# A change to a kernel

A Trainium2 kernel in raw Bass for eight cores. Each change is traced through the code before it is run; then its result is given, and at the end why.

## The reference

~~~python
import jax, jax.numpy as jnp
from jax import lax
import numpy as np
D_MODEL = 2048
BATCH = 8
SEQ = 2048
DEPTH = 1
HEAD_DIM = 128
N_HEADS_SB = 8
N_HEADS_FOX = 8
D_SB = N_HEADS_SB * HEAD_DIM
D_FOX = N_HEADS_FOX * HEAD_DIM
D_FF = -(-8 * D_MODEL // (3 * 256)) * 256
Q_BLOCK = 128
RMS_EPS = 1e-6
SPLIT_SIZES = (D_SB, D_SB, D_SB, D_FOX, D_FOX, D_FOX, N_HEADS_FOX, D_MODEL, D_MODEL)
SPLIT_POINTS = (D_SB, 2 * D_SB, 3 * D_SB,
                3 * D_SB + D_FOX, 3 * D_SB + 2 * D_FOX, 3 * D_SB + 3 * D_FOX,
                3 * D_SB + 3 * D_FOX + N_HEADS_FOX,
                3 * D_SB + 3 * D_FOX + N_HEADS_FOX + D_MODEL)
D_IN = 3 * D_SB + 3 * D_FOX + N_HEADS_FOX + 2 * D_MODEL
kernel_name = "hybrid_stickbreak_forgetting_gated_block"
def rms_norm(x, g):
    xf = x.astype(jnp.float32)
    y = xf * lax.rsqrt(jnp.mean(xf * xf, axis=-1, keepdims=True) + RMS_EPS)
    return (y * g.astype(jnp.float32)).astype(x.dtype)
def split_heads(t, n_heads):
    b, s, _ = t.shape
    return t.reshape(b, s, n_heads, HEAD_DIM).transpose(0, 2, 1, 3)
def merge_heads(t):
    b, h, s, d = t.shape
    return t.transpose(0, 2, 1, 3).reshape(b, s, h * d)
def stick_breaking_block(q_blk, k, v, q_start):
    tq, tk = q_blk.shape[2], k.shape[2]
    z = jnp.einsum("bhqd,bhkd->bhqk", q_blk, k).astype(jnp.float32) * (HEAD_DIM ** -0.5)
    t_idx = q_start + jnp.arange(tq)[:, None]
    s_idx = jnp.arange(tk)[None, :]
    mask = s_idx < t_idx
    log_keep = jnp.where(mask, jax.nn.log_sigmoid(-z), 0.0)
    between = lax.cumsum(log_keep, axis=3, reverse=True) - log_keep
    w = jnp.where(mask, jnp.exp(jax.nn.log_sigmoid(z) + between), 0.0)
    return jnp.einsum("bhqk,bhkd->bhqd", w.astype(v.dtype), v)
def forgetting_block(q_blk, k, v, cum_q, cum_k, q_start):
    tq, tk = q_blk.shape[2], k.shape[2]
    logits = jnp.einsum("bhqd,bhkd->bhqk", q_blk, k).astype(jnp.float32) * (HEAD_DIM ** -0.5)
    logits = logits + cum_q[..., :, None] - cum_k[..., None, :]
    t_idx = q_start + jnp.arange(tq)[:, None]
    s_idx = jnp.arange(tk)[None, :]
    logits = jnp.where(s_idx <= t_idx, logits, -jnp.inf)
    p = jax.nn.softmax(logits, axis=-1)
    return jnp.einsum("bhqk,bhkd->bhqd", p.astype(v.dtype), v)
def token_mixer(u, w_in, b_forget, w_branch_sb, w_branch_fox, w_out):
    s = u.shape[1]
    proj = u @ w_in
    q_sb, k_sb, v_sb, q_fx, k_fx, v_fx, f_logit, g_sb, g_fx = jnp.split(proj, SPLIT_POINTS, axis=-1)
    q_sb, k_sb, v_sb = (split_heads(t, N_HEADS_SB) for t in (q_sb, k_sb, v_sb))
    q_fx, k_fx, v_fx = (split_heads(t, N_HEADS_FOX) for t in (q_fx, k_fx, v_fx))
    log_f = jax.nn.log_sigmoid((f_logit + b_forget).astype(jnp.float32))
    cum = lax.cumsum(log_f.transpose(0, 2, 1), axis=2)
    outs_sb, outs_fx = [], []
    for i in range(s // Q_BLOCK):
        q0, q1 = i * Q_BLOCK, (i + 1) * Q_BLOCK
        outs_sb.append(stick_breaking_block(q_sb[:, :, q0:q1], k_sb[:, :, :q1], v_sb[:, :, :q1], q0))
        outs_fx.append(forgetting_block(q_fx[:, :, q0:q1], k_fx[:, :, :q1], v_fx[:, :, :q1],
                                        cum[:, :, q0:q1], cum[:, :, :q1], q0))
    o_sb = merge_heads(jnp.concatenate(outs_sb, axis=2))
    o_fx = merge_heads(jnp.concatenate(outs_fx, axis=2))
    merged = jax.nn.sigmoid(g_sb) * (o_sb @ w_branch_sb) + jax.nn.sigmoid(g_fx) * (o_fx @ w_branch_fox)
    return merged @ w_out
def swiglu(u, w_gate, w_up, w_down):
    return (jax.nn.silu(u @ w_gate) * (u @ w_up)) @ w_down
def setup_inputs(seed: int = 0) -> dict:
    key = jax.random.key(seed)
    ks = jax.random.split(key, 14)
    f32 = jnp.float32
    def dense(k, fan_in, fan_out):
        return jax.random.normal(k, (DEPTH, fan_in, fan_out), f32) * (fan_in ** -0.5)
    def gain(k):
        return 1.0 + 0.02 * jax.random.normal(k, (DEPTH, D_MODEL), f32)
    return {
        "x": jax.random.normal(ks[0], (BATCH, SEQ, D_MODEL), f32),
        "norm_mix_pre": gain(ks[1]),
        "norm_mix_post": gain(ks[2]),
        "w_in": dense(ks[3], D_MODEL, D_IN),
        "b_forget": 3.0 + 0.1 * jax.random.normal(ks[4], (DEPTH, N_HEADS_FOX), f32),
        "w_branch_sb": dense(ks[5], D_SB, D_MODEL),
        "w_branch_fox": dense(ks[6], D_FOX, D_MODEL),
        "w_out": dense(ks[7], D_MODEL, D_MODEL),
        "norm_ffn_pre": gain(ks[8]),
        "norm_ffn_post": gain(ks[9]),
        "w_ffn_gate": dense(ks[10], D_MODEL, D_FF),
        "w_ffn_up": dense(ks[11], D_MODEL, D_FF),
        "w_ffn_down": dense(ks[12], D_FF, D_MODEL),
    }
def reference(x, norm_mix_pre, norm_mix_post, w_in, b_forget, w_branch_sb, w_branch_fox, w_out,
              norm_ffn_pre, norm_ffn_post, w_ffn_gate, w_ffn_up, w_ffn_down):
    h = x
    for l in range(DEPTH):
        mix = token_mixer(rms_norm(h, norm_mix_pre[l]), w_in[l], b_forget[l],
                          w_branch_sb[l], w_branch_fox[l], w_out[l])
        h = h + rms_norm(mix, norm_mix_post[l])
        ff = swiglu(rms_norm(h, norm_ffn_pre[l]), w_ffn_gate[l], w_ffn_up[l], w_ffn_down[l])
        h = h + rms_norm(ff, norm_ffn_post[l])
    return h
~~~

## The kernel

This version passes the check below. Parts that the changes do not touch are left out, as marked.

~~~python
import numpy as np
import ml_dtypes
from contextlib import ExitStack
import concourse.bass as bass
import concourse.mybir as mybir
from concourse.bass_utils import run_bass_kernel_spmd
F32 = mybir.dt.float32
BF16 = mybir.dt.bfloat16
AF = mybir.ActivationFunctionType
ALU = mybir.AluOpType
D = 2048
S = 2048
NH = 8
DH = 128
DFF = 5632
DIN = 10248
KC = D // 128
FC = DFF // 128
NB = S // 128
NCH = S // 512
EPS = 1e-6
SCALE = DH ** -0.5
COL_F = 6144
COL_GSB = 6152
COL_GFX = 8200
EPOCH = 30000
class Res:
    __slots__ = ("name", "w", "rs")
    def __init__(self, name):
        self.name = name
        self.w = None
        self.rs = {}
class DSem:
    __slots__ = ("sem", "count")
    def __init__(self, sem):
        self.sem = sem
        self.count = 0
class Eng:
    def __init__(self, kb, name):
        self.kb = kb
        self.name = name
        self.sem = kb.new_sem("e_" + name)
        self.own_sems = {self.sem}
        self.count = 0
        self.waited = {}
        self.prog = []
    def wait(self, ev):
        sem, val = ev
        if self.waited.get(sem, 0) >= val:
            return
        self.prog.append(("w", sem, val))
        self.waited[sem] = val
    def tick(self):
        if self.count >= EPOCH:
            self.sem = self.kb.new_sem("e_" + self.name)
            self.own_sems.add(self.sem)
            self.count = 0
        self.count += 1
        return (self.sem, self.count)
# ... lines 60 to 72 left out
class KB:
    def __init__(self, nc, stack):
        self.nc = nc
        self.stack = stack
        self.nsem = 0
        self.pe = Eng(self, "pe")
        self.act = Eng(self, "act")
        self.dve = Eng(self, "dve")
        self.pool = Eng(self, "pool")
        self.sp = Eng(self, "sp")
    def new_sem(self, name):
        self.nsem += 1
        return self.stack.enter_context(self.nc.semaphore(f"{name}_{self.nsem}"))
    def dsem(self, name):
        return DSem(self.new_sem("d_" + name))
    @staticmethod
    def _deps(reads, writes):
        evs = []
        for r in reads:
            if r.w is not None:
                evs.append(r.w)
        for r in writes:
            if r.w is not None:
                evs.append(r.w)
            for s, v in r.rs.items():
                evs.append((s, v))
        return evs
    @staticmethod
    def _commit(ev, reads, writes):
        s, v = ev
        for r in reads:
            if r.rs.get(s, 0) < v:
                r.rs[s] = v
        for r in writes:
            r.w = ev
            r.rs = {}
    def op(self, E, meth, kw, reads=(), writes=()):
        return self.group(E, [(meth, kw)], reads, writes)
    def group(self, E, calls, reads=(), writes=()):
        for ev in self._deps(reads, writes):
            if E is self.pe and ev[0] in E.own_sems:
                continue
            E.wait(ev)
        ev = E.tick()
        E.prog.append(("o", list(calls), ev[0], 1))
        self._commit(ev, reads, writes)
        return ev
    def dma(self, Q, ds, out, in_, reads=(), writes=()):
        return self.dma_multi(Q, ds, [(out, in_)], reads, writes)
    def dma_multi(self, Q, ds, pairs, reads=(), writes=()):
        for ev in self._deps(reads, writes):
            Q.wait(ev)
        Q.prog.append(("o", [("dma_start", dict(out=o, in_=i)) for o, i in pairs], ds.sem, 16))
        ds.count += 16 * len(pairs)
        ev = (ds.sem, ds.count)
        self._commit(ev, reads, writes)
        return ev
class Alloc:
    BASE = 16512
    LIMIT = 16512 + 212736
    def __init__(self, nc):
        self.nc = nc
        self.top = self.BASE
        self.n = 0
        self.live = []
        self.dead = []
    def mark(self):
        return self.top
    def release(self, m):
        keep = []
        for it in self.live:
            (self.dead if it[0] >= m else keep).append(it)
        self.live = keep
        self.top = m
    def kill(self, res):
        keep = []
        for it in self.live:
            (self.dead if it[2] is res else keep).append(it)
        self.live = keep
    def register(self, off, end, res):
        for (o, e, r) in self.dead:
            if o < end and off < e:
                evs = list(r.rs.items())
                if r.w is not None:
                    evs.append(r.w)
                for s_, v in evs:
                    if res.rs.get(s_, 0) < v:
                        res.rs[s_] = v
        self.live.append((off, end, res))
    def alloc(self, name, shape, dtype):
        nbytes = int(np.prod(shape[1:])) * (2 if dtype == BF16 else 4)
        off = (self.top + 63) // 64 * 64
        assert off + nbytes <= self.LIMIT, f"SBUF overflow allocating {name}: {off + nbytes - self.LIMIT} over"
        self.top = off + nbytes
        self.last_off = off
        self.last_end = off + nbytes
        self.n += 1
        return self.nc.alloc_sbuf_tensor_at(f"{name}_{self.n}", shape, dtype, offset=off)
class Filler:
    def __init__(self, items, nticks):
        self.items = list(items)
        self.left = max(1, nticks)
        self.credit = 0.0
    def tick(self, w=1):
        if self.items:
            self.credit += len(self.items) * min(1.0, w / max(1, self.left))
        self.left -= w
        while self.credit >= 1.0 - 1e-9 and self.items:
            self.items.pop(0)()
            self.credit -= 1.0
    def burst(self, k):
        for _ in range(k):
            if self.items:
                self.items.pop(0)()
    def flush(self):
        while self.items:
            self.items.pop(0)()
class Slot:
    def __init__(self, kb, name, shape, dtype, dma=False):
        self.t = kb.al.alloc(name, shape, dtype)
        self.r = Res(name)
        kb.al.register(kb.al.last_off, kb.al.last_end, self.r)
        self.ds = kb.dsem(name) if dma else None
        self.kb = kb
        self.name = name
        self.off = kb.al.last_off
    def view(self, shape, dtype):
        kb = self.kb
        kb.al.n += 1
        return kb.nc.alloc_sbuf_tensor_at(f"{self.name}_v{kb.al.n}", shape, dtype, offset=self.off)
class WStream:
    def __init__(self, kb, stage, q):
        self.kb = kb
# ... lines 206 to 208 left out
        self.far = 1
        self.hold = False
        self.ce = kb.dve
        self.items = []
        self.at = []
        self.turn = 0
        self.nc = 0
        self.nu = 0
    def add(self, src, dst, own=False):
        self.items.append((src, dst, own))
    def queue(self, q):
        self.q = q
        for sl in self.stage:
            sl.ds = self.kb.dsem(sl.name)
    def load(self):
        sl = self.stage[self.turn % len(self.stage)]
        self.turn += 1
        src = self.items[len(self.at)][0]
        self.kb.dma(self.q, sl.ds, sl.t[:, :, :].rearrange("p a b -> p (a b)"),
                    src.rearrange("p a b -> p (a b)"), writes=[sl.r])
        self.at.append(sl)
    def pump(self):
        kb = self.kb
        while self.nc < len(self.items):
            src, dst, own = self.items[self.nc]
            if self.nc >= self.nu + (self.far if own else self.ahead):
                break
            if len(self.at) == self.nc:
                self.load()
            sl = self.at[self.nc]
            kb.op(self.ce, "tensor_copy", dict(out=dst.t[:, :, :].rearrange("p a b -> p (a b)"),
                                              in_=sl.t[:, :, :].rearrange("p a b -> p (a b)")),
                  reads=[sl.r], writes=[dst.r])
            self.nc += 1
        while not self.hold and len(self.at) < min(len(self.items), self.nc + len(self.stage)):
            self.load()
    def use(self):
        dst = self.items[self.nu][1]
        self.nu += 1
        self.pump()
        return dst
def build_nc(debug=None, upto=99):
    nc = bass.Bass("TRN2", target_bir_lowering=False)
    G = {}
    G["wqkv_t"] = nc.dram_tensor("wqkv_t", [48, 128, KC, 128], F32, kind="ExternalInput").ap()
    G["wf_t"] = nc.dram_tensor("wf_t", [128, KC, 8], F32, kind="ExternalInput").ap()
    G["wg_t"] = nc.dram_tensor("wg_t", [32, 128, KC, 128], F32, kind="ExternalInput").ap()
    G["wb_t"] = nc.dram_tensor("wb_t", [KC, 128, 2 * NH, 128], F32, kind="ExternalInput").ap()
    G["wo_t"] = nc.dram_tensor("wo_t", [16, 128, 4, 512], F32, kind="ExternalInput").ap()
    G["wfg_t"] = nc.dram_tensor("wfg_t", [FC, 128, KC, 128], F32, kind="ExternalInput").ap()
    G["wfu_t"] = nc.dram_tensor("wfu_t", [FC, 128, KC, 128], F32, kind="ExternalInput").ap()
    G["wfd_t"] = nc.dram_tensor("wfd_t", [44, 128, 4, 512], F32, kind="ExternalInput").ap()
    G["bf_d"] = nc.dram_tensor("bfg", [128, 128], F32, kind="ExternalInput").ap()
    G["cbf_d"] = nc.dram_tensor("cbf", [128, 3 * 128], BF16, kind="ExternalInput").ap()
    G["cf_d"] = nc.dram_tensor("cf32", [128, 4 * 128 + 1], F32, kind="ExternalInput").ap()
    G["x"] = nc.dram_tensor("x", [S, D], F32, kind="ExternalInput").ap()
    G["grow"] = nc.dram_tensor("grow", [4, 128, D], F32, kind="ExternalInput").ap()
    G["out"] = nc.dram_tensor("out", [S, D], F32, kind="ExternalOutput").ap()
    G["OTs"] = nc.dram_tensor("OTs", [2 * NH, DH, S], BF16).ap()
    G["Ls"] = nc.dram_tensor("Ls", [NH, NB, 128], F32).ap()
    G["mixs"] = nc.dram_tensor("mixs", [S, D], F32).ap()
    G["hs"] = nc.dram_tensor("hs", [S, D], F32).ap()
    G["u2s"] = nc.dram_tensor("u2s", [S, D], BF16).ap()
    G["ffs"] = nc.dram_tensor("ffs", [S, D], F32).ap()
    G["dbg"] = None
    if debug is not None:
        G["dbg"] = {k: nc.dram_tensor("dbg_" + k, shp, dt, kind="ExternalOutput").ap()
                    for k, (shp, dt) in debug.items()}
    with ExitStack() as top:
        arena = top.enter_context(nc.sbuf_tensor("arena", [128, 212736], mybir.dt.uint8))
        kb = KB(nc, top)
        kb.al = Alloc(nc)
        banks = []
        pairs = []
        for i in range(4):
            t = top.enter_context(nc.psum_tensor(f"ps{i}", [128, 1024], F32))
            rs = [Res(f"ps{i}_{j}") for j in range(2)]
            banks += [(t[:, j * 512:(j + 1) * 512], rs[j]) for j in range(2)]
            pairs.append((t, rs))
        _emit(nc, kb, banks, pairs, G, upto)
        with nc.Block() as block:
            @block.sync
            def _(e):
                kb.sp.replay(e)
            @block.tensor
            def _(e):
                kb.pe.replay(e)
            @block.scalar
            def _(e):
                kb.act.replay(e)
            @block.vector
            def _(e):
                kb.dve.replay(e)
            @block.gpsimd
            def _(e):
                kb.pool.replay(e)
    return nc
def _emit(nc, kb, banks, pairs, G, upto):
    PE, ACT, DVE, POOL, SP = kb.pe, kb.act, kb.dve, kb.pool, kb.sp
    al = kb.al
    wqkv_t, wf_t, wg_t, wb_t, wo_t = G["wqkv_t"], G["wf_t"], G["wg_t"], G["wb_t"], G["wo_t"]
    wfg_t, wfu_t, wfd_t = G["wfg_t"], G["wfu_t"], G["wfd_t"]
    bf_d, cbf_d, cf_d, out = G["bf_d"], G["cbf_d"], G["cf_d"], G["out"]
    OTs, mixs, hs, ffs, u2s, dbg = G["OTs"], G["mixs"], G["hs"], G["ffs"], G["u2s"], G["dbg"]
    xn, grow, Ls = G["x"], G["grow"], G["Ls"]
    final_events = []
    cbf = Slot(kb, "cbf", [128, 3 * 128], BF16, dma=True)
    cf = Slot(kb, "cf", [128, 4 * 128 + 1], F32, dma=True)
    bfg = Slot(kb, "bfg", [128, 128], F32, dma=True)
    kb.dma(SP, cbf.ds, cbf.t[:, :], cbf_d, writes=[cbf.r])
    def small_loads():
        kb.dma(SP, bfg.ds, bfg.t[:, :], bf_d, writes=[bfg.r])
        kb.dma(SP, wf32.ds, wf32.t[:, :, :], wf_t, writes=[wf32.r])
    kb.dma(SP, cf.ds, cf.t[:, :], cf_d, writes=[cf.r])
    msb_bf = cbf.t[:, 0:128]
    mfx_bf = cbf.t[:, 128:256]
    ident_bf = cbf.t[:, 256:384]
    tri_f = cf.t[:, 0:128]
    ones_f = cf.t[:, 128:256]
    pre_f = cf.t[:, 256:384]
    eps_f = cf.t[:, 512:513]
    ssum = Slot(kb, "ssum", [128, 64], F32)
    rst = Slot(kb, "rst", [128, 64], F32)
    wf32 = Slot(kb, "wf32", [128, KC, 8], F32, dma=True)
    wfb = Slot(kb, "wfb", [128, KC, 8], BF16)
    zf = Slot(kb, "zf", [128, 128], F32)
    za = Slot(kb, "za", [128, 128], F32)
    cumL = Slot(kb, "cumL", [128, 128], F32, dma=True)
    mx = Slot(kb, "mx", [128, 16], F32)
    wst = [Slot(kb, f"wst{i}", [128, KC, 128], F32, dma=True) for i in range(2)]
    wbf = [Slot(kb, f"wbf{i}", [128, KC, 128], BF16) for i in range(4)]
    mX = al.mark()
    WT0 = Slot(kb, "WT0", [128, 12, 512], BF16)
    Pr = Slot(kb, "Pr", [128, S], BF16)
    assert al.mark() - mX == KC * 128 * 8
    uTh = [Slot(kb, f"uT{i}", [128, KC, S // 2], BF16) for i in range(2)]
    uTr = [Res(f"uT_{i}") for i in range(NB)]
    uTr[0], uTr[8] = uTh[0].r, uTh[1].r
    for i in range(NB):
        if i % 8:
            kb.al.live.append((uTh[i // 8].off, uTh[i // 8].off + KC * S, uTr[i]))
    uTg = [Res(f"uTg_{i}") for i in range(NB)]
    for i in range(NB):
        kb.al.live.append((uTh[i // 8].off, uTh[i // 8].off + KC * S, uTg[i]))
    m_att = al.mark()
    def uTs(k, a, b):
        hf = a // 1024
        return uTh[hf].t[:, k, a - hf * 1024:b - hf * 1024]
    def dump(name, src_ap, src_res, dst_ap=None):
        if dbg is None or name not in dbg:
            return
        ds = kb.dsem("dbg" + name)
        ev = kb.dma(SP, ds, dbg[name] if dst_ap is None else dst_ap, src_ap, reads=[src_res])
        final_events.append(ev)
    def finish():
        for ev in final_events:
            SP.wait(ev)
    def mk_qkv(par):
        q_ = Slot(kb, f"qT{par}", [128, S], BF16)
        k_ = Slot(kb, f"kT{par}", [128, S], BF16)
        v_ = Slot(kb, f"V{par}", [128, NB, 128], BF16)
        return (q_, k_, v_)
    m_q = al.mark()
    al.top = al.LIMIT - 6 * S
# ... lines 373 to 375 left out
    NXS = 5
# ... lines 377 to 386 left out
    def xload(i):
        kb.dma(SP, xs[i % NXS].ds, xs[i % NXS].t[:, :], xn[i * 128:(i + 1) * 128, :], writes=[xs[i % NXS].r])
# ... lines 389 to 417 left out
    bF, rF = banks[4]
    def f_block(blk):
        calls = [("matmul", dict(out=bF[:, blk:128:NB], lhsT=uTs(k, blk * 128, (blk + 1) * 128),
                                 rhs=wfb.t[:, k, :], start=(k == 0), stop=(k == KC - 1))) for k in range(KC)]
        kb.group(PE, calls, reads=[uTr[blk], uTg[blk], wfb.r], writes=[rF])
    evq = []
    clock = {"t": 0, "row": 0, "step": 0, "defer": False}
    def run_evq(bank=None, before=1 << 30):
        for it in list(evq):
            if it[2] < before and (bank is None or it[0] == bank):
                evq.remove(it)
                it[1]()
    def take_bank(i):
        run_evq(bank=i)
        return banks[i]
    def defer(bank, fn):
        if clock["defer"]:
            evq.append((bank, fn, clock["step"]))
        else:
            fn()
    def copy_out(bank, dst, src, sc, wr):
        if clock["defer"]:
            evq.append((bank, lambda: kb.op(ACT, "activation", dict(out=dst, in_=src, func=AF.Copy, scale=sc), writes=wr),
                        clock["step"]))
        else:
            kb.op(DVE, "tensor_scalar", dict(out=dst, in0=src, scalar1=sc, scalar2=None, op0=ALU.mult), writes=wr)
    def at(off, *a, **kw):
        sv = al.top
        al.top = off
        sl = Slot(kb, *a, **kw)
        assert sl.off == off
        al.top = sv
        return sl
# ... lines 451 to 466 left out
        def g1_():
            i_ = cnt["p"] % 2
            bt, br_ = take_bank(i_)
            cnt["p"] += 1
            kb.op(PE, "matmul", dict(out=bt[:, 0:128], lhsT=zf.t[:, :], rhs=tri_f, start=True, stop=True),
                  reads=[zf.r, cf.r], writes=[br_])
            copy_out(i_, za.t[:, :], bt[:, 0:128], 1.0, [br_, za.r])
            gt["i"] = i_
        def g2_():
            run_evq(bank=gt["i"])
            i_ = cnt["p"] % 2
            bt, br_ = take_bank(i_)
            cnt["p"] += 1
            kb.op(PE, "matmul", dict(out=bt[:, 0:128], lhsT=pre_f, rhs=za.t[:, :], start=True, stop=True),
                  reads=[za.r, cf.r], writes=[br_])
            copy_out(i_, mx.t[:, 0:1], bt[:, 127:128], 1.0, [br_, mx.r])
            gt["i"] = i_
        def g3_():
            run_evq(bank=gt["i"])
            kb.op(DVE, "tensor_scalar", dict(out=cumL.t[:, :], in0=za.t[:, :], scalar1=mx.t[:, 0:1], scalar2=None,
                                             op0=ALU.add), reads=[za.r, mx.r], writes=[cumL.r])
            kb.dma(POOL, cumL.ds, Ls.rearrange("h b t -> (h b) t"), cumL.t[:, :], reads=[cumL.r], writes=[L_res])
# ... lines 489 to 491 left out
        qT, kT, V = qkv[par]
        got = {}
        def wsl(j):
            if w3 is not None:
                return w3[j]
            if j not in got:
                got[j] = ws.use()
            return got[j]
# ... lines 500 to 543 left out
        qT, kT, V = qkv[0]
        def qk(i, b, w, dst, sc):
            bt, br_ = banks[b]
            kb.group(PE, [("matmul", dict(out=bt[:, i % 4 * 128:(i % 4 + 1) * 128], lhsT=w.t[:, k, :],
                                          rhs=uTs(k, i * 128, (i + 1) * 128), start=(k == 0), stop=(k == KC - 1)))
                          for k in range(KC)], reads=[w.r, uTr[i], uTg[i]], writes=[br_])
            if i % 4 == 3:
                copy_out(b, dst.t[:, (i - 3) * 128:(i + 1) * 128], bt[:, :], sc, [br_, dst.r])
        def v(i):
            bt, br_ = banks[1]
            kb.group(PE, [("matmul", dict(out=bt[:, i % 4 * 128:(i % 4 + 1) * 128], lhsT=uTs(k, i * 128, (i + 1) * 128),
                                          rhs=w3[2].t[:, k, :], start=(k == 0), stop=(k == KC - 1)))
                          for k in range(KC)], reads=[w3[2].r, uTr[i], uTg[i]], writes=[br_])
            if i % 4 == 3:
                copy_out(1, V.t[:, i - 3:i + 1, :].rearrange("p a b -> p (a b)"), bt[:, :], 1.0, [br_, V.r])
# ... lines 559 to 579 left out
    fi = front_items([ws.use() for _ in range(3)])
    kb.op(POOL, "memset", dict(ap=Pr.t[:, :], constant=1.0), writes=[Pr.r])
    kb.op(DVE, "memset", dict(ap=rs1.t[:, 63:64], constant=1.0), writes=[rs1.r])
    kb.op(ACT, "activation", dict(out=rs1.t[:, 63:64], in_=rs1.t[:, 63:64], func=AF.Exp, scale=-0.5), writes=[rs1.r])
    FSEQ = {1: "K0 F0 K1 F1", 2: "Q0 Q1 K2 F2 Q2", 3: "V0 V1 V2 K3 F3 Q3"}
    todo = []
    for i in range(4, NB):
        todo += [f"{n_}{i}" for n_ in "KFQV"]
    todo = ["V3"] + todo
    front_block(0)
    for i in range(NB):
        if i + 1 < NB:
            front_block(i + 1)
        front_turn(i)
        if i == 0:
            kb.op(DVE, "tensor_copy", dict(out=wfb.t[:, :, :], in_=wf32.t[:, :, :]), reads=[wf32.r], writes=[wfb.r])
        if i == 11:
            ws.hold = False
            ws.pump()
        if i == 14:
            ws.ahead = 1
            ws.pump()
        if i < 4:
            its = FSEQ.get(i, "").split()
        else:
            m_ = todo.index(f"V{i}") + 1 - min(i - 3, 4)
            its = todo[:m_] if i < NB - 1 else list(todo)
            del todo[:len(its)]
        for it in list(its):
# ... lines 609 to 613 left out
    WT = [WT0, WT1]
    WTr = [[WT[e].r] + [Res(f"WT{e}_{r}") for r in range(1, 4)] for e in range(2)]
    for e in range(2):
        for r_ in WTr[e][1:]:
            kb.al.register(WT[e].off, WT[e].off + (12 + 4 * e) * 1024, r_)
    Wr = [Slot(kb, f"W{i}", [128, S], BF16, dma=True) for i in range(4)]
    WrH = [[w_.r, Res(f"W{i}h")] for i, w_ in enumerate(Wr)]
    for i, w_ in enumerate(Wr):
        kb.al.register(w_.off, w_.off + 2 * S, WrH[i][1])
    fx = {"past8": False, "Lhi": Slot(kb, "Lhi", [128, 1024], F32, dma=True),
          "Llo": [Slot(kb, f"Llo{i}", [128, 1024], F32, dma=True) for i in range(2)]}
    m_row = al.mark()
    g0_, gits = gate_items()
    g0_()
    ws.queue(POOL)
    ws.ahead = 2
    ws.pump()
    kp = [Slot(kb, f"kp{i}", [128, S], F32) for i in range(2)]
    def fox_setup():
        al.release(m_row)
        fx["lg"] = [Slot(kb, f"lg{i}", [128, S], F32) for i in range(2)]
    def loadL(h, part):
        if h >= NH:
            return
        sl = fx["Lhi"] if part else fx["Llo"][h % 2]
        src = Ls[h:h + 1, 8 * part:8 * part + 8, :].rearrange("h b t -> h (b t)").broadcast_to([128, 1024])
        kb.dma(POOL, sl.ds, sl.t[:, :], src, reads=[L_res], writes=[sl.r])
    pieces = []
    for hx in range(2 * NH):
        for i in range(NB - 1, -1, -1):
            n = 128 * (i + 1)
            if n > 1024:
                pieces.append((hx, i, 1024, n, False))
                pieces.append((hx, i, 0, 1024, True))
            else:
                pieces.append((hx, i, 0, n, True))
    G_ = len(pieces)
    zp = [pairs[1], pairs[2]]
    pvq = []
    late = []
    LAG = 6500
    def Zp(g):
        hx, i, a, b, last = pieces[g]
        qT, kT, V = qkv[hx % 2]
        t, rs = zp[g % 2]
        calls = []
        for cc in range(a, b, 512):
            e = min(cc + 512, b)
            dg = e == 128 * (i + 1)
            calls.append(("matmul", dict(out=t[:, cc - a:e - a], lhsT=qT.t[:, i * 128:(i + 1) * 128], rhs=kT.t[:, cc:e],
                                         start=True, stop=True)))
            if dg:
                calls.append(("matmul", dict(out=t[:, e - 128 - a:e - a], lhsT=ident_bf, rhs=msb_bf if hx < NH else mfx_bf,
                                             start=False, stop=True, skip_group_check=True)))
        kb.group(PE, calls, reads=[qT.r, kT.r, cbf.r], writes=rs)
    def turn(hx, i, row):
        c, r = divmod(i, 4)
        e = c % 2
        while any(p[2] == e for p in pvq):
            pvq.pop(0)[1]()
        w, ds = Wr[row % 4], Wr[row % 4].ds
        rd, wr = WrH[row % 4], [WTr[e][r]]
        for ev in kb._deps(rd, wr):
            SP.wait(ev)
        SP.prog.append(("o", [("dma_start_transpose", dict(out=WT[e].t[:, 0:i + 1, r * 128:(r + 1) * 128],
                                                           in_=w.t[:, 0:(i + 1) * 128]))], ds.sem, 16))
        ds.count += 16
        kb._commit((ds.sem, ds.count), rd, wr)
        if r == 0:
            st_ = {}
            for b0 in range(0, 4 * c + 4, 8):
                pvq.append((clock["t"] + LAG, lambda b0=b0: PV(hx, c, b0, st_), e, hx))
    def PV(hx, c, b0, st_):
        e = c % 2
        V = qkv[hx % 2][2]
# ... lines 689 to 694 left out
        bO, rO = st_["b"]
        kb.group(PE, [("matmul", dict(out=bO[:, max(0, 128 * (b - 4 * c)):512], lhsT=V.t[:, b, :],
                                      rhs=WT[e].t[:, b, max(0, 128 * (b - 4 * c)):512],
                                      start=(b == 0), stop=(b == 0 or b == n - 1), skip_group_check=True))
                      for b in range(b0, min(b0 + 8, n))], reads=[V.r] + WTr[e], writes=[rO])
        if b0 + 8 >= n:
            ost = st_["o"]
            def ev():
                kb.op(ACT, "activation", dict(out=ost.t[:, :], in_=bO[:, :], func=AF.Copy), writes=[rO, ost.r])
                kb.dma(POOL, ost.ds, OTs[hx, :, c * 512:(c + 1) * 512], ost.t[:, :], reads=[ost.r], writes=[OT_res[hx][c]])
            defer(st_["i"], ev)
    def X_sb(g):
        hx, i, a, b, last = pieces[g]
        t, rs = zp[g % 2]
        row = clock["row"]
        k_, w_, wh = kp[row % 2], Wr[row % 4], WrH[row % 4]
        n = 128 * (i + 1)
        kb.op(ACT, "activation", dict(out=k_.t[:, a:b], in_=t[:, 0:b - a], func=AF.Sigmoid, scale=-1.0),
              writes=rs + [k_.r])
        kb.op(ACT, "activation", dict(out=w_.t[:, a:b], in_=t[:, 0:b - a], func=AF.Sigmoid),
              writes=rs + [wh[1 if a else 0]])
        if last:
            kb.op(DVE, "tensor_tensor_scan", dict(out=Pr.t[:, n - 2::-1], data0=k_.t[:, n - 1:0:-1],
                                                  data1=k_.t[:, n - 1:0:-1], initial=1.0, op0=ALU.mult, op1=ALU.min),
                  reads=[k_.r], writes=[Pr.r])
            kb.op(DVE, "tensor_tensor", dict(out=w_.t[:, 0:n], in0=w_.t[:, 0:n], in1=Pr.t[:, 0:n], op=ALU.mult),
                  reads=[Pr.r], writes=wh)
            turn(hx, i, row)
            clock["row"] += 1
    def X_fox(g):
        hx, i, a, b, last = pieces[g]
        h = hx - NH
        t, rs = zp[g % 2]
        row = clock["row"]
        lg, w_, wh = fx["lg"][row % 2], Wr[row % 4], WrH[row % 4]
        n = 128 * (i + 1)
        p = row % 2
        L = fx["Lhi"] if a else fx["Llo"][h % 2]
        kb.op(DVE, "tensor_tensor", dict(out=lg.t[:, a:b], in0=t[:, 0:b - a], in1=L.t[:, 0:b - a], op=ALU.add),
              reads=[L.r], writes=rs + [lg.r])
        head_end = i == NB - 1
        if late and head_end:
            late.pop(0)()
        if not last:
            return
        nm = mx.t[:, p * 8 + 2:p * 8 + 3]
        kb.op(DVE, "tensor_reduce", dict(out=nm, in_=lg.t[:, 0:n], axis=mybir.AxisListType.X, op=ALU.max, negate=True),
              reads=[lg.r], writes=[mxr[p]])
        den = mx.t[:, p * 8 + 3:p * 8 + 4]
        kb.op(ACT, "activation", dict(out=w_.t[:, 0:n], in_=lg.t[:, 0:n], func=AF.Exp, bias=nm, accum_out=den),
              reads=[lg.r, mxr[p]], writes=wh + [dnr[p]])
        if late:
            late.pop(0)()
        def norm(row=row, den=den, p=p, n=n, w_=w_, wh=wh, hx=hx, i=i):
            rc = mx.t[:, p * 8 + 4:p * 8 + 5]
            kb.op(DVE, "reciprocal", dict(out=rc, in_=den), reads=[dnr[p]], writes=[rcr[p]])
            kb.op(ACT, "activation", dict(out=w_.t[:, 0:n], in_=w_.t[:, 0:n], func=AF.Copy, scale=rc),
                  reads=[rcr[p]], writes=wh)
            turn(hx, i, row)
        late.append(norm)
        clock["row"] += 1
        if i == 8:
            loadL(h + 1, 1)
            fx["past8"] = True
        if h == NH - 1 and i == 7:
            for s_ in fx["lg"]:
                al.kill(s_.r)
            ot_early(range(4, 9))
        if h == NH - 1 and i == 5:
            assert not any(p_[2] == 1 for p_ in pvq)
            for r_ in WTr[1]:
                al.kill(r_)
            ot_early(range(4))
        if i == 0:
            loadL(h + 2, 0)
    mxr = [mx.r, Res("mx1")]
    dnr = [Res(f"dn{i}") for i in range(2)]
    rcr = [Res(f"rc{i}") for i in range(2)]
    def weight(g):
        hx, i, a, b, last = pieces[g]
        return b - a + 300
    sgT = []
    gseq = [(0, 0), (0, 1), (1, 0), (1, 1), (2, 0)]
    OTo = [m_att + 1024 * k_ for k_ in (22, 24, 26, 28, 62, 64, 70, 72, 74, 16, 18, 20, 54, 56, 58, 60)]
    OTt = {}
    def ot_load(h, hf):
        kb.dma(POOL, OTt[h].ds, OTt[h].t[:, :], OTs[h, :, hf * 1024:(hf + 1) * 1024],
               reads=[OT_res[h][2 * hf + i] for i in range(2)], writes=[OTt[h].r])
    def ot_early(hs):
        for h in hs:
            OTt[h] = at(OTo[h], f"OT{h}", [128, 1024], BF16, dma=True)
        for h in hs:
            ot_load(h, 0)
    def pre_gates():
        while any(p[3] < 2 * NH - 1 for p in pvq):
            pvq.pop(0)[1]()
        sv, lim = al.top, al.LIMIT
# ... lines 792 to 801 left out
    def gate_pre_items(gi):
        st_ = {}
        out_ = []
        for tc in range(2):
            for a in range(2):
                def f(tc=tc, a=a):
                    if not sgT:
                        pre_gates()
                    if gi == 4 and len(sgT) == 8:
                        assert fx["past8"]
                        al.kill(fx["Lhi"].r)
                        for i_ in range(2):
                            sgT.append(at(fx["Lhi"].off + 2048 * i_, f"sg{8 + i_}", [128, 512], F32))
                    if tc == 0 and a == 0:
                        st_["w"] = ws.use()
                    w = st_["w"]
# ... lines 818 to 821 left out
                    bt, br_ = st_["b"]
                    kb.group(PE, [("matmul", dict(out=bt[:, :], lhsT=w.t[:, k, :], rhs=uTs(k, tc * 512, (tc + 1) * 512),
                                                  start=(k == 0), stop=(k == KC - 1))) for k in range(8 * a, 8 * a + 8)],
                             reads=[w.r] + uTr[4 * tc:4 * tc + 4] + uTg[4 * tc:4 * tc + 4], writes=[br_])
# ... lines 826 to 831 left out
    tail_items = []
    def new_filler(hx):
        items = []
        if hx + 1 < 2 * NH:
            k_, q_, v_ = proj_items((hx + 1) % 2)
            items = k_ + q_ + v_
        else:
            items = [lambda: None] * 4 + sum([gate_pre_items(gi) for gi in range(len(gseq))], [])
            tail_items.extend(items[-4:])
            items = items[:-4]
        if hx == 0:
            items[16:16] = [gits[2]]
            items[12:12] = [gits[1]]
            items[8:8] = [gits[0]]
        if hx == 2 * NH - 2:
            for n_, (c, j) in enumerate(gseq + [(2, 1)]):
                ws.add(wg_t[c + j * KC], wbf[n_ % 4])
            ws.add(wb_t[0], wbf[2])
            ws.add(wb_t[1], wbf[3])
        return Filler(items, 24 * 300 + 17408)
    filler = new_filler(0)
    filler.burst(1)
    Zp(0)
    Zp(1)
    clock["defer"] = True
    for g in range(G_):
        hx = pieces[g][0]
        clock["step"] = g
        if hx == NH and pieces[g][1] == NB - 1 and pieces[g][2]:
            fox_setup()
        if g == 30:
            loadL(0, 1)
            loadL(0, 0)
            loadL(1, 0)
        if hx < NH:
            X_sb(g)
            run_evq(before=g)
        else:
            run_evq(before=g)
            X_fox(g)
        if g + 2 < G_:
            if pieces[g + 2][0] != pieces[g + 1][0]:
                filler.flush()
                run_evq()
                filler = new_filler(pieces[g + 2][0])
            filler.tick(weight(g + 2))
            Zp(g + 2)
        clock["t"] += weight(g)
        if pvq and pvq[0][0] <= clock["t"]:
            pvq.pop(0)[1]()
    filler.flush()
# ... lines 883 to 889 left out
    run_evq()
    clock["defer"] = False
    al.release(m_att)
    al.LIMIT += 6 * S
    if upto <= 3:
        return finish()
    TH = 1024
    TB = TH // 128
    mix_res = [[Res(f"mix{t}_{n}") for n in range(4)] for t in range(NB)]
    ff_res = [[Res(f"ff{t}_{n}") for n in range(4)] for t in range(NB)]
    h_res = [Res(f"h{t}") for t in range(NB)]
    u2_res = [Res(f"u2{t}") for t in range(NB)]
    nofill = Filler([], 1)
    mK = al.mark()
    for r_ in (WT0.r, Pr.r) + tuple(WTr[0]):
        al.kill(r_)
    al.top = mX
# ... lines 907 to 912 left out
    for hf in range(2):
        for c in range(KC + 2):
            back += [wg_t[c + j * KC] for j in range(2) if c < KC] + ([wb_t[c - 2]] if c >= 2 else [])
        back += [wo_t[i] for i in range(16)]
    for hf in range(2):
        for f in range(FC):
            back += [wfg_t[f], wfu_t[f]]
        back += [wfd_t[i] for i in range(44 if hf == 0 else 33)]
    back.insert(7, back.pop(9))
    for n_, src in enumerate(back):
        if n_ >= 8:
            ws.add(src, ring[(n_ + 2) % 6])
    def rstd_cols(src, dst, c0, c1, fresh):
        kb.op(ACT, "activation", dict(out=dst.t[:, c0:c1], in_=src, func=AF.Ln, scale=1.0 / D, bias=eps_f),
              reads=[cf.r] + fresh, writes=[dst.r])
        kb.op(ACT, "activation", dict(out=dst.t[:, c0:c1], in_=dst.t[:, c0:c1], func=AF.Exp, scale=-0.5),
              writes=[dst.r])
    def load_grow(i):
        g_ = Slot(kb, f"grow{i}", [128, D], F32, dma=True)
        kb.dma(POOL, g_.ds, g_.t[:, :], grow[i], writes=[g_.r])
        return g_
# ... lines 934 to 947 left out
        def tile(c, j, tc):
            return sg[(4 * c + 2 * j + tc) % 12]
        def gate(c, j):
            w = ws.use()
            for tc in range(2):
                bt, br_ = banks[2 * j + tc]
                tsl = (t0 + tc * 512, t0 + (tc + 1) * 512)
                kb.group(PE, [("matmul", dict(out=bt[:, :], lhsT=w.t[:, k, :], rhs=uTs(k, *tsl),
                                              start=(k == 0), stop=(k == KC - 1))) for k in range(KC)],
                         reads=[w.r, uTh[hf].r], writes=[br_])
                s_ = tile(c, j, tc)
                kb.op(ACT, "activation", dict(out=s_.t[:, :], in_=bt[:, :], func=AF.Sigmoid), writes=[br_, s_.r])
# ... lines 960 to 1001 left out
    def evac(hf, tb, n, gt, st, junk, col, dram, res):
        bt, br_ = banks[tb]
        kb.op(DVE, "tensor_tensor", dict(out=st.t[:, :], in0=bt[:, :], in1=gt.t[:, n * 512:(n + 1) * 512], op=ALU.mult),
              reads=[gt.r], writes=[br_, st.r])
        kb.op(ACT, "activation", dict(out=junk.t[:, :], in_=bt[:, :], func=AF.Square,
                                      accum_out=ssum.t[:, col:col + 1]), writes=[br_, junk.r, ssum.r])
        if dram is not None:
            t_ = hf * TB + tb
            kb.dma(POOL, st.ds, dram[t_ * 128:(t_ + 1) * 128, n * 512:(n + 1) * 512], st.t[:, :],
                   reads=[st.r], writes=[res[t_][n]])
    NST = 5
# ... lines 1013 to 1045 left out
            def load():
                kb.dma(POOL, hb.ds, hb.t[:, :], mixs[rows, :], reads=mix_res[t_], writes=[hb.r])
                kb.dma(POOL, xb.ds, xb.t[:, :], xn[rows, :], writes=[xb.r])
            def work():
                kb.op(DVE, "scalar_tensor_tensor", dict(out=hb.t[:, :], in0=hb.t[:, :], scalar=rst.t[:, rcol + tb:rcol + tb + 1],
                                                        in1=xb.t[:, :], op0=ALU.mult, op1=ALU.add),
                      reads=[rst.r, xb.r], writes=[hb.r])
                kb.op(ACT, "activation", dict(out=ub[:, :], in_=hb.t[:, :], func=AF.Square, accum_out=st1.t[:, 0:1]),
                      reads=[hb.r], writes=[xb.r, st1.r])
                kb.dma(POOL, hb.ds, hs[rows, :], hb.t[:, :], reads=[hb.r], writes=[h_res[t_]])
                rstd_cols(st1.t[:, 0:1], st1, 1, 2, [])
                kb.op(DVE, "scalar_tensor_tensor", dict(out=ub[:, :], in0=hb.t[:, :], scalar=st1.t[:, 1:2],
                                                        in1=g2.t[:, :], op0=ALU.mult, op1=ALU.mult),
                      reads=[hb.r, st1.r, g2.r], writes=[xb.r])
                kb.dma(POOL, us, u2s[rows, :], ub[:, :], reads=[xb.r], writes=[u2_res[t_]])
# ... lines 1061 to 1065 left out
    def load_u2T(hf, tb, u2T, u2Tr):
        t_ = hf * TB + tb
        for ev in kb._deps([u2_res[t_]], [u2Tr[tb]]):
            SP.wait(ev)
        ds = tsem[tb]
        SP.prog.append(("o", [("dma_start_transpose", dict(out=u2T.t[:, :, tb * 128:(tb + 1) * 128],
                                                           in_=u2s[t_ * 128:(t_ + 1) * 128, :]))], ds.sem, 16))
        ds.count += 16
        kb._commit((ds.sem, ds.count), [u2_res[t_]], [u2Tr[tb]])
# ... lines 1075 to 1101 left out
        def mk(tb):
            t_ = hf * TB + tb
            rows = slice(t_ * 128, (t_ + 1) * 128)
            def load():
                kb.dma(POOL, fb.ds, fb.t[:, :], ffs[rows, :], reads=ff_res[t_], writes=[fb.r])
                kb.dma(POOL, hb.ds, hb.t[:, :], hs[rows, :], reads=[h_res[t_]], writes=[hb.r])
            def work():
                kb.op(DVE, "scalar_tensor_tensor", dict(out=fb.t[:, :], in0=fb.t[:, :], scalar=rst.t[:, rcol + tb:rcol + tb + 1],
                                                        in1=hb.t[:, :], op0=ALU.mult, op1=ALU.add),
                      reads=[rst.r, hb.r], writes=[fb.r])
                final_events.append(kb.dma(POOL, fb.ds, out[rows, :], fb.t[:, :], reads=[fb.r]))
            return [load, work]
# ... lines 1114 to 1116 left out
    def nomid(n, g):
        return None
# ... lines 1119 to 1143 left out
    def mid1(n, g):
        if 4 * n + g in turns:
            load_u2T(0, turns.index(4 * n + g), u2T, u2Tr)
# ... lines 1147 to 1159 left out
    def mid2(n, g):
        if n >= 1 and g in (2, 5, 8):
            k = (n - 1) * 3 + g // 3
            if k < TB:
                load_u2T(1, k, u2T, u2Tr)
# ... lines 1165 to 1176 left out
    for i in range(11):
        ws.add(wfd_t[33 + i], wl[i], True)
    def mid3(n, g):
        if n == 2:
            ws.far = 4 + g
# ... lines 1182 to 1195 left out
    def lastload(tb):
        t_ = TB + tb
        rows = slice(t_ * 128, (t_ + 1) * 128)
        f_, h_ = fb[tb % 3], hb[tb % 3]
        kb.dma(POOL, h_.ds, h_.t[:, :], hs[rows, :], reads=[h_res[t_]], writes=[h_.r])
        kb.dma(POOL, f_.ds, f_.t[:, 0:1536], ffs[rows, 0:1536], reads=ff_res[t_][0:3], writes=fq[tb % 3])
    lastload(0)
    lastload(1)
    for tb in range(TB):
# ... lines 1205 to 1209 left out
        bt, br_ = banks[tb]
        kb.group(PE, [("matmul", dict(out=bt[:, :], lhsT=aT.t[:, f, tb * 128:(tb + 1) * 128],
                                      rhs=wls[f // 4].t[:, :, :].rearrange("p a b -> p (a b)")[:, (f % 4) * 512:(f % 4 + 1) * 512],
                                      start=(f == 0), stop=(f == FC - 1))) for f in range(FC)],
                 reads=Ar + [w_.r for w_ in wls], writes=[br_])
        kb.op(ACT, "activation", dict(out=junk.t[:, :], in_=bt[:, :], func=AF.Square,
                                      accum_out=ssum.t[:, tb * 4 + 3:tb * 4 + 4]), writes=[br_, junk.r, ssum.r])
        kb.op(DVE, "tensor_tensor", dict(out=f_.t[:, 1536:2048], in0=bt[:, :], in1=gf.t[:, 1536:2048], op=ALU.mult),
              reads=[gf.r], writes=[br_, fq[tb % 3][1]])
        kb.op(DVE, "tensor_reduce", dict(out=rst.t[:, 48:49], in_=ssum.t[:, tb * 4:tb * 4 + 4],
                                         axis=mybir.AxisListType.X, op=ALU.add), reads=[ssum.r], writes=[rst.r])
        rstd_cols(rst.t[:, 48:49], rst, 49, 50, [])
        for q in range(2):
            qs = slice(q * 1024, (q + 1) * 1024)
            kb.op(DVE, "scalar_tensor_tensor", dict(out=f_.t[:, qs], in0=f_.t[:, qs], scalar=rst.t[:, 49:50],
                                                    in1=h_.t[:, qs], op0=ALU.mult, op1=ALU.add),
                  reads=[rst.r, h_.r], writes=[fq[tb % 3][q]])
            final_events.append(kb.dma(ACT if q else SP, fds[tb % 3 + 3 * q], out[rows, qs], f_.t[:, qs],
                                       reads=[fq[tb % 3][q]]))
    finish()
def _consts():
    j = np.arange(128)[:, None]
    s = np.arange(128)[None, :]
    cb = np.concatenate([
        np.where(s >= j, -1e30, 0.0),
        np.where(s > j, -1e30, 0.0),
        np.eye(128),
    ], axis=1).astype(ml_dtypes.bfloat16)
    before = (j // NB == s // NB) & (j % NB < s % NB)
    cfm = np.concatenate([(j <= s).astype(np.float32), np.ones((128, 128), np.float32),
                          before.astype(np.float32), np.eye(128, dtype=np.float32),
                          np.full((128, 1), EPS, np.float32)], axis=1)
    return np.ascontiguousarray(cb), np.ascontiguousarray(cfm)
def make_in_maps(inputs, cores):
    cb, cfm = _consts()
    g = np.stack([np.asarray(inputs[k], np.float32)[0] for k in
                  ("norm_mix_pre", "norm_mix_post", "norm_ffn_pre", "norm_ffn_post")])
    bfg = np.ascontiguousarray(np.broadcast_to(
        np.repeat(np.asarray(inputs["b_forget"], np.float32)[0], NB)[None, :], (128, 128)))
    def tiles(w):
        w = np.asarray(w, np.float32)
        K_, N_ = w.shape
        return np.ascontiguousarray(w.reshape(K_ // 128, 128, N_ // 128, 128).transpose(2, 1, 0, 3))
    def wide(w):
        w = np.asarray(w, np.float32)
        K_, N_ = w.shape
        t = w.reshape(K_ // 512, 4, 128, N_ // 512, 512).transpose(3, 0, 2, 1, 4)
        return np.ascontiguousarray(t.reshape(-1, 128, 4, 512))
# ... lines 1258 to 1260 left out
    shared = {
# ... lines 1262 to 1269 left out
        "grow": np.ascontiguousarray(np.broadcast_to(g[0:4, None, :], (4, 128, D))),
        "bfg": bfg, "cbf": cb, "cf32": cfm,
    }
    x = np.asarray(inputs["x"], np.float32)
# ... lines 1274 to 1279 left out
def kernel(**inputs):
    nc = build_nc()
    in_maps = make_in_maps(inputs, list(range(8)))
    res = run_bass_kernel_spmd(nc, in_maps, core_ids=list(range(8)))
    out = np.stack([np.asarray(r["out"], np.float32) for r in res.results])
    return out
~~~

## The check

Each version is built for the chip and then run in the instruction-level simulator with its race detector on. The run must end, and the outputs must be finite and agree with the reference within bounds. A version can fail by a data race, a semaphore race, a deadlock, NaN or inf, wrong values, a read of memory that it has not written, or a refusal by the build. The simulator fills memory that was never written with NaN and refuses most reads of bytes that still belong to an earlier tile. The race detector takes semaphore waits and drains, with what follows from them, as order. Queue order serves between TensorE's matmuls and transposes, except in the row-tile case below; on another engine it does not order a compute instruction's write after an earlier compute instruction's read, whatever the distance. It also counts as data races, when nothing orders them, two engines on one PSUM bank and 32-partition quadrant, reads included; two matmuls from different row tiles of one tiling mode into one bank and quadrant; and two Pool instructions in which different Q7 cores both read or both write the same 16 partitions, the cores being counted from each operand's start partition. A wait on an engine's compute instruction covers its earlier compute instructions. Most reads of SBUF or PSUM bytes last written under another tensor's name are refused, padding included.

## Change 1, to the kernel above

~~~diff
--- before.py
+++ after.py
@@ -259,7 +259,7 @@
     G["wfu_t"] = nc.dram_tensor("wfu_t", [FC, 128, KC, 128], F32, kind="ExternalInput").ap()
     G["wfd_t"] = nc.dram_tensor("wfd_t", [44, 128, 4, 512], F32, kind="ExternalInput").ap()
     G["bf_d"] = nc.dram_tensor("bfg", [128, 128], F32, kind="ExternalInput").ap()
-    G["cbf_d"] = nc.dram_tensor("cbf", [128, 3 * 128], BF16, kind="ExternalInput").ap()
+    G["cbf_d"] = nc.dram_tensor("cbf", [128, 4 * 128], BF16, kind="ExternalInput").ap()
     G["cf_d"] = nc.dram_tensor("cf32", [128, 4 * 128 + 1], F32, kind="ExternalInput").ap()
     G["x"] = nc.dram_tensor("x", [S, D], F32, kind="ExternalInput").ap()
     G["grow"] = nc.dram_tensor("grow", [4, 128, D], F32, kind="ExternalInput").ap()
@@ -312,7 +312,7 @@
     OTs, mixs, hs, ffs, u2s, dbg = G["OTs"], G["mixs"], G["hs"], G["ffs"], G["u2s"], G["dbg"]
     xn, grow, Ls = G["x"], G["grow"], G["Ls"]
     final_events = []
-    cbf = Slot(kb, "cbf", [128, 3 * 128], BF16, dma=True)
+    cbf = Slot(kb, "cbf", [128, 4 * 128], BF16, dma=True)
     cf = Slot(kb, "cf", [128, 4 * 128 + 1], F32, dma=True)
     bfg = Slot(kb, "bfg", [128, 128], F32, dma=True)
     kb.dma(SP, cbf.ds, cbf.t[:, :], cbf_d, writes=[cbf.r])
@@ -320,7 +320,8 @@
         kb.dma(SP, bfg.ds, bfg.t[:, :], bf_d, writes=[bfg.r])
         kb.dma(SP, wf32.ds, wf32.t[:, :, :], wf_t, writes=[wf32.r])
     kb.dma(SP, cf.ds, cf.t[:, :], cf_d, writes=[cf.r])
-    msb_bf = cbf.t[:, 0:128]
+    low_bf = cbf.t[:, 0:128]
+    upp_bf = cbf.t[:, 384:512]
     mfx_bf = cbf.t[:, 128:256]
     ident_bf = cbf.t[:, 256:384]
     tri_f = cf.t[:, 0:128]
@@ -629,9 +630,16 @@
     ws.ahead = 2
     ws.pump()
     kp = [Slot(kb, f"kp{i}", [128, S], F32) for i in range(2)]
+    Um, Umr = fx["Llo"][1].view([128, S], BF16), fx["Llo"][1].r
+    kb.op(POOL, "memset", dict(ap=Um[:, 0:S - 128], constant=0.0), writes=[Umr])
+    kb.op(POOL, "tensor_copy", dict(out=Um[:, S - 128:S], in_=upp_bf), reads=[cbf.r], writes=[Umr])
     def fox_setup():
         al.release(m_row)
         fx["lg"] = [Slot(kb, f"lg{i}", [128, S], F32) for i in range(2)]
+    def mask_next(h, i):
+        L = fx["Lhi"] if i >= 8 else fx["Llo"][h % 2]
+        blk = L.t[:, (i % 8) * 128:(i % 8 + 1) * 128]
+        kb.op(POOL, "tensor_tensor", dict(out=blk, in0=blk, in1=mfx_bf, op=ALU.add), reads=[cbf.r], writes=[L.r])
     def loadL(h, part):
         if h >= NH:
             return
@@ -659,13 +667,9 @@
         calls = []
         for cc in range(a, b, 512):
             e = min(cc + 512, b)
-            dg = e == 128 * (i + 1)
             calls.append(("matmul", dict(out=t[:, cc - a:e - a], lhsT=qT.t[:, i * 128:(i + 1) * 128], rhs=kT.t[:, cc:e],
                                          start=True, stop=True)))
-            if dg:
-                calls.append(("matmul", dict(out=t[:, e - 128 - a:e - a], lhsT=ident_bf, rhs=msb_bf if hx < NH else mfx_bf,
-                                             start=False, stop=True, skip_group_check=True)))
-        kb.group(PE, calls, reads=[qT.r, kT.r, cbf.r], writes=rs)
+        kb.group(PE, calls, reads=[qT.r, kT.r], writes=rs)
     def turn(hx, i, row):
         c, r = divmod(i, 4)
         e = c % 2
@@ -713,10 +717,13 @@
               writes=rs + [k_.r])
         kb.op(ACT, "activation", dict(out=w_.t[:, a:b], in_=t[:, 0:b - a], func=AF.Sigmoid),
               writes=rs + [wh[1 if a else 0]])
+        if b == n:
+            kb.op(POOL, "tensor_tensor", dict(out=w_.t[:, n - 128:n], in0=w_.t[:, n - 128:n], in1=low_bf, op=ALU.mult),
+                  reads=[cbf.r], writes=[wh[1 if a else 0]])
         if last:
             kb.op(DVE, "tensor_tensor_scan", dict(out=Pr.t[:, n - 2::-1], data0=k_.t[:, n - 1:0:-1],
-                                                  data1=k_.t[:, n - 1:0:-1], initial=1.0, op0=ALU.mult, op1=ALU.min),
-                  reads=[k_.r], writes=[Pr.r])
+                                                  data1=Um[:, S - 1:S - n:-1], initial=1.0, op0=ALU.mult, op1=ALU.max),
+                  reads=[k_.r, Umr], writes=[Pr.r])
             kb.op(DVE, "tensor_tensor", dict(out=w_.t[:, 0:n], in0=w_.t[:, 0:n], in1=Pr.t[:, 0:n], op=ALU.mult),
                   reads=[Pr.r], writes=wh)
             turn(hx, i, row)
@@ -732,6 +739,11 @@
         L = fx["Lhi"] if a else fx["Llo"][h % 2]
         kb.op(DVE, "tensor_tensor", dict(out=lg.t[:, a:b], in0=t[:, 0:b - a], in1=L.t[:, 0:b - a], op=ALU.add),
               reads=[L.r], writes=rs + [lg.r])
+        if a if i > 8 else last:
+            if i:
+                mask_next(h, i - 1)
+            elif h + 1 < NH:
+                mask_next(h + 1, NB - 1)
         head_end = i == NB - 1
         if late and head_end:
             late.pop(0)()
@@ -859,10 +871,11 @@
         clock["step"] = g
         if hx == NH and pieces[g][1] == NB - 1 and pieces[g][2]:
             fox_setup()
+            mask_next(0, NB - 1)
+            loadL(1, 0)
         if g == 30:
             loadL(0, 1)
             loadL(0, 0)
-            loadL(1, 0)
         if hx < NH:
             X_sb(g)
             run_evq(before=g)
@@ -1231,9 +1244,10 @@
     j = np.arange(128)[:, None]
     s = np.arange(128)[None, :]
     cb = np.concatenate([
-        np.where(s >= j, -1e30, 0.0),
+        np.where(s < j, 1.0, 0.0),
         np.where(s > j, -1e30, 0.0),
         np.eye(128),
+        np.where(s < j, 0.0, 1.0),
     ], axis=1).astype(ml_dtypes.bfloat16)
     before = (j // NB == s // NB) & (j % NB < s % NB)
     cfm = np.concatenate([(j <= s).astype(np.float32), np.ones((128, 128), np.float32),
~~~

### Trace

1. The diff in order.
 - `cbf_d` and slot `cbf` go from 384 to 512 bf16 columns, 768 to 1024 bytes a partition.
 - `msb_bf` goes; `low_bf` is columns 0:128 and `upp_bf` is 384:512.
 - `Um` is a bf16 [128, 2048] view over `Llo[1]`, with `Umr` its Res; a Pool memset and a Pool copy fill it.
 - `mask_next` is a Pool add of `mfx_bf` into one 128-column block of `Lhi` or `Llo`.
 - `Zp` loses the accumulating mask matmul and its `cbf.r` read (PSUM `pairs[1]`, `pairs[2]`).
 - `X_sb` gains a Pool multiply of the diagonal block of `w_`; the scan's `data1` becomes reversed `Um`, with op1 `max`.
 - `X_fox` calls `mask_next` after reading L.
 - At the first fox piece `mask_next(0, 15)` and `loadL(1, 0)` are issued; the latter leaves `g == 30`.
 - `_consts` supplies the two 0/1 masks.

2. Constants. `cb` holds four 128-wide blocks: s<j as 1, s>j as -1e30, identity, and s>=j as 1. The DRAM tensor, slot and full-slot DMA are all 512 wide, so `upp_bf` is loaded under the name `cbf`. The Pool copy has `reads=[cbf.r]`, which waits for that DMA.

3. Does `Um` fit and is it written whole? 2048 × 2 = 4096 bytes, equal to `Llo[1]`'s 1024 × 4. Memset covers 0:1920 and the copy 1920:2048. Both have `writes=[Umr]`; `Umr` is the slot's own Res, so dependencies inherited from dead front tiles in `register` are waited for. `group` skips own-engine events for PE only, so the second Pool op waits for the first. The scan reads under the name `Um`. Closed.

4. Scan indices. `data0=k_.t[:, n - 1:0:-1]` has n-1 elements; `Um[:, S - 1:S - n:-1]` has n-1. Trips:
 - i=15: n=2048, both run 2047 down to 1, with output 2046 down to 0.
 - i=7: n=1024, k runs 1023..1 and Um 2047..1025.
 - i=0: n=128, k runs 127..1 and Um 2047..1921.

 Key m meets Um[2048-n+m], so the diagonal block always meets `upp_bf` and older keys meet 0.

5. Scan values. The state becomes max(k[m]·state, U[m]). For local s>=j U is 1; k is a sigmoid and at most 1, so the state is exactly 1. For s<j U is 0, k·state is nonnegative, and the product stands. Pr[m-1] is therefore the product of k over unmasked keys above m-1, which the old masked k (value 1) also gave. Is Pr[n-1] stale? The scan never writes it, but it is finite: 1 from the memset for i=15, then an earlier row's value. `low_bf` at s=127 is 0 for every j up to 127, so w[n-1] is 0.

6. The `w_` mask. `if b == n` fires once a row. For i=15 it is piece (1024, 2048), block 1920:2048, Res `wh[1]`; for i=8 it is piece (1024, 1152), block 1024:1152, again `wh[1]`; for i=7 it is (0, 1024), `wh[0]`. The Pool op waits for ACT's sigmoid because that Res's `w` is ACT's event. The DVE multiply has `writes=wh` and waits for Pool. `_commit` dropping the ACT event loses nothing, as Pool waited for it. Later rows reach the slot through the transpose's read event. The in-place operation keeps identical partitions, all operands starting at partition 0, so no Q7 core crosses. All operands are SBUF, so the rule in the Trainium skill's PSUM page that GpSimd cannot touch PSUM is met.

7. `Zp` without the mask. Each 512-column matmul has `start=True`, covers its own bank and writes every column later read. Waits on `rs` stay. No accumulation onto old data remains. Nothing depended on the removed PE wait for `cbf` in printed lines; the masks' new readers each list `cbf.r`.

8. Fox masks, h=0. `mask_next(0, 15)` adds to Lhi block 7. `loadL(0, 1)` at g=30 wrote it, and `writes=[L.r]` waits for that DMA. Row 15's high piece reads Lhi 0:1024, masked at block 7. Then `a if i > 8` is 1024 and Lhi block 6 is masked for row 14, which reads 0:896 only, so masked block 7 is not met. Row 9 masks Lhi block 0 for row 8.

9. Does row 8 mask Llo too early? For i=8 the condition is `last`, the (0, 1024) piece, and the add follows the DVE read of `Llo` in emission, with a WAR wait through `L.r`. Row 8 sees block 7 unmasked; row 7 sees it masked. Row 1 masks block 0 for row 0. Rows 15 to 9 see clean Llo: the trigger there is their high piece, whose target is in Lhi. Closed.

10. Head change. At i=8 `loadL(h + 1, 1)` refills Lhi; at i=0 `mask_next(h + 1, 15)` adds to block 7 of that new content, waiting for the DMA. Then `loadL(h + 2, 0)` refills `Llo[h % 2]`, clearing its masks. At h=7 the guard `h + 1 < NH` stops the add, so nothing new touches Lhi after row 8's read. The body of `pre_gates` is partly left out; no new access is later than the old last read of each L buffer.

11. `loadL(1, 0)` moved. It is emitted after every `X_sb`, and `writes=[sl.r]` holds the scan reads of `Umr`, so it waits for the last scan. It overwrites all 4096 bytes under the `Llo` name before head 1 reads them. Its semaphore has no other load outstanding; `loadL(3, 0)` waits for it and its readers.

12. Deadlock? Every new wait names an event emitted earlier, including Pool's wait for the last scan. The emission order is therefore a valid completion order.

13. Fox values. lg = z + (L - 1e30) is finite fp32; the diagonal is kept since the mask is s>j, so the maximum is a real logit and exp gives 0 for masked entries.

14. Operand rules. The scan mixes fp32 and bf16 inputs, and the Pool add is fp32 plus bf16 in place. The Trainium skill's VectorE page describes fp32 internal compute, and its warning about two SBUF inputs in different quadrants does not apply: all start at partition 0. It states no ban on these dtypes.

15. Space. Growth is 256 bytes. `m_att` moves to 16512 + 121216 = 137728. With 12288 bytes reserved at the top, 79232 remain. The visible attention slots (second qkv 12288, WT1 16384, Wr 16384, L buffers 12288, kp 16384) sum to 73728, leaving 5504. The output slots are in left-out lines; the `OTo` offset of 74 KiB with 2 KiB tiles suggests an end near 76 KiB, or 77824, still 1408 below. Later phases' totals cannot be formed. The WT0 + Pr assertion stays 16384, as every slot is padded to 64.

16. Weighing. No fault was found. The riskiest new access is `Um` sharing bytes with `Llo[1]`, closed by `Um, Umr = fx["Llo"][1].view([128, S], BF16), fx["Llo"][1].r` with the moved `loadL(1, 0)`; next is the mask order around row 8, closed by `if a if i > 8 else last`. The residue is 256 bytes in unseen allocations and the mixed dtypes. The forecast is a pass.

Verdict before the run: it passes the check (chance of passing: 87 in 100).

### Result

The version passed the check. It also gave the right result on a Trainium2 chip.

## Why change 1 passed

A near version gave wrong values:

~~~text
output 0 (8, 2048, 2048): relative error 3.605e-02 (under 2e-2 is asked for); farthest at (3, 1024, 1173): 0.20049065351486206 for -4.8343400955200195
~~~

From that version to this one:

~~~diff
--- before.py
+++ after.py
@@ -740,5 +740,5 @@
         kb.op(DVE, "tensor_tensor", dict(out=lg.t[:, a:b], in0=t[:, 0:b - a], in1=L.t[:, 0:b - a], op=ALU.add),
               reads=[L.r], writes=rs + [lg.r])
-        if a or (last and i <= 8):
+        if a if i > 8 else last:
             if i:
                 mask_next(h, i - 1)
~~~

The mask is now added in place into the L rows, so each block must be masked only after the last row that needs it unmasked. Row 8 is the delicate one: it has two pieces, (1024, 1152) reading `Lhi` and then (0, 1024) reading `Llo`, while `mask_next(h, 7)` writes block 7 of `Llo`. `if a if i > 8 else last` delays that add to row 8's second piece, after its DVE read of `Llo`.

The near version's `if a or (last and i <= 8)` also fires on row 8's first piece, because `a` is 1024. Block 7 then already holds -1e30 for s > j when the second piece reads it, and the wait through `L.r` makes that order certain. Query 1024 + j wrongly loses keys 897 + j to 1023. Query 1024, with j = 0, loses 127 keys, the most of any query in the row, and the message's farthest element is at token 1024. The second add at `last` only deepens a mask that row 7 needs anyway. The deciding rule, that a block stays unmasked until row 8 has read it, comes from the code; the message's token agrees with it.

The trace in hindsight. The forecast was right. Step 9 decided it: it put row 8's add on the (0, 1024) piece, after the `Llo` read. Step 16 ranked the `Um` sharing above this; the near version broke at the second-ranked place.

Step 7 is false in "Each 512-column matmul": the width is `e - cc`, which is 128 for row 0 and for row 8's upper piece; its conclusion holds, as those columns are all that is read.

The pass settles step 14's doubt over mixed fp32 and bf16 operands, on chip too, and step 15's space. Step 15 rested on left-out allocations and a guess from `OTo`; step 10 partly on the left-out body of `pre_gates`.

To carry over. When a mask moves from the per-row scores into a buffer shared by successive rows, walk the row that is split over two buffers and check that each block is masked only after the last row needing it clean has read it.
